# A change to a kernel

A Trainium2 kernel in raw Bass. Each change is traced through the code before it is run; then its result is given, and at the end why.

## The inputs

From the reference program:

~~~python
D_MODEL = 1024
BATCH = 1
SEQ = 512
DEPTH = 2
DEC_BATCH = 1
DEC_SEQ = 32
PAST_LEN = 512
CHUNK = 64
N_RET_HEADS = 4
RET_DK = 128
RET_DV = 256
RET_ROPE_THETA = 10000.0
N_DIFF_HEADS = 8
DIFF_HD = 64
DIFF_ROT = DIFF_HD // 4
ROPE_THETA = 500000.0
Q_BLOCK = 128
D_FF = 2816
CONV_W = 3
EPS = 1e-6
RET_QK = N_RET_HEADS * RET_DK
RET_V = N_RET_HEADS * RET_DV
DIFF_W = N_DIFF_HEADS * 2 * DIFF_HD
SPLITS = (RET_QK, RET_QK, RET_V, RET_V, DIFF_W, DIFF_W, DIFF_W, D_MODEL, D_MODEL)
IN_W = sum(SPLITS)
kernel_name = 'hybrid_retention_diffattn_streaming_step'
_drawn_inputs = setup_inputs
def setup_inputs(seed: int = 0) -> dict:
    key = jax.random.key(seed)
    ks = jax.random.split(key, 24)
    def nrm(k, shape, scale):
        return jax.random.normal(k, shape, jnp.float32) * scale
    return {
        'x_prompt': nrm(ks[0], (BATCH, SEQ, D_MODEL), 1.0),
        'x_sample': nrm(ks[1], (DEC_BATCH, DEC_SEQ, D_MODEL), 1.0),
        'cache_k': nrm(ks[2], (DEPTH, DEC_BATCH, PAST_LEN, N_DIFF_HEADS, 2 * DIFF_HD), 1.0),
        'cache_v': nrm(ks[3], (DEPTH, DEC_BATCH, PAST_LEN, N_DIFF_HEADS, 2 * DIFF_HD), 1.0),
        'state_ret': nrm(ks[4], (DEPTH, DEC_BATCH, N_RET_HEADS, RET_DK, RET_DV), 0.5),
        'state_conv': nrm(ks[5], (DEPTH, DEC_BATCH, CONV_W - 1, 2 * D_FF), 1.0),
        'norm1_g': 1.0 + nrm(ks[6], (DEPTH, D_MODEL), 0.05),
        'w_in': nrm(ks[7], (DEPTH, D_MODEL, IN_W), D_MODEL ** -0.5),
        'ret_norm_g': 1.0 + nrm(ks[8], (DEPTH, RET_DV), 0.05),
        'q_norm_g': 1.0 + nrm(ks[9], (DEPTH, DIFF_HD), 0.05),
        'k_norm_g': 1.0 + nrm(ks[10], (DEPTH, DIFF_HD), 0.05),
        'lambda_q1': nrm(ks[11], (DEPTH, DIFF_HD), 0.1),
        'lambda_k1': nrm(ks[12], (DEPTH, DIFF_HD), 0.1),
        'lambda_q2': nrm(ks[13], (DEPTH, DIFF_HD), 0.1),
        'lambda_k2': nrm(ks[14], (DEPTH, DIFF_HD), 0.1),
        'diff_norm_g': 1.0 + nrm(ks[15], (DEPTH, 2 * DIFF_HD), 0.05),
        'w_branch_a': nrm(ks[16], (DEPTH, RET_V, D_MODEL), RET_V ** -0.5),
        'w_branch_b': nrm(ks[17], (DEPTH, DIFF_W, D_MODEL), DIFF_W ** -0.5),
        'w_out': nrm(ks[18], (DEPTH, D_MODEL, D_MODEL), D_MODEL ** -0.5),
        'norm2_g': 1.0 + nrm(ks[19], (DEPTH, D_MODEL), 0.05),
        'w_up': nrm(ks[20], (DEPTH, D_MODEL, 2 * D_FF), D_MODEL ** -0.5),
        'conv_w': nrm(ks[21], (DEPTH, CONV_W, 2 * D_FF), CONV_W ** -0.5),
        'conv_b': nrm(ks[22], (DEPTH, 2 * D_FF), 0.02),
        'w_down': nrm(ks[23], (DEPTH, D_FF, D_MODEL), D_FF ** -0.5),
    }
def setup_inputs(seed=0):
    import zlib
    import numpy as np
    out = dict(_drawn_inputs(seed))
    spreads = {}
    factors = {'conv_b': 2.787}
    for name, (base, spread) in spreads.items():
        noise = np.random.default_rng([zlib.crc32(name.encode()), seed]).standard_normal(out[name].shape)
        drawn = base * np.exp(spread * noise) if base else spread * noise
        out[name] = __import__('jax').numpy.asarray(drawn.astype(out[name].dtype))
    for name, factor in factors.items():
        out[name] = (out[name] * factor).astype(out[name].dtype)
    return out
~~~

## The kernel

This version passes the check below. Parts that the changes do not touch are left out, as marked.

~~~python
from contextlib import ExitStack
import numpy as np
import concourse.bass as bass
from concourse import mybir
F32 = mybir.dt.float32
F32R = mybir.dt.float32r
ALU = mybir.AluOpType
ACT = mybir.ActivationFunctionType
AX = mybir.AxisListType.X
ds = bass.ds
P = 128
DEPTH = 2
D_MODEL = 1024
SEQ = 512
DEC = 32
PAST = 512
TOK = SEQ + DEC
HALF = TOK // 2
NT = SEQ // P
TILES = NT + 1
ROWS = [P] * NT + [DEC]
RET_HEADS, RET_DK, RET_DV = 4, 128, 256
DIFF_HEADS, DIFF_HD, DIFF_ROT = 8, 64, 16
HW = 2 * DIFF_HD
# ... lines 25 to 28 left out
UC = 256
# ... lines 30 to 62 left out
        np.eye(P, dtype=f), rc.reshape(P, -1), rs.reshape(P, -1), dc.reshape(P, -1), dsn.reshape(P, -1),
# ... lines 64 to 83 left out
        self.e, self.known, self.seen, self.handles = eng, known, seen, handles
# ... lines 85 to 111 left out
    def at(self, sem, key=None, k=None):
        if k is None:
            k = self.known.keys[(self.phase, sem, key)] if self.known else 1
        k = max(k, self.waited.get(sem, k))
        self.waited[sem] = k
        if self.known is None:
            return self.handles(sem), 1
        c = self.known
        if self.phase == "P":
            return self.handles(sem), k
        value = c.per.get("P", {}).get(sem, 0) + k
        if self.phase == "end":
            return self.handles(sem), value + DEPTH * c.layer(sem)
        value += c.start(self.phase).get(sem, 0)
        if c.layer(sem):
            value = self.layer * c.layer(sem) + value
        each = c.per.get(self.phase, {}).get(sem, 0)
        if self.index is not None and each:
            value = self.index * each + value
        return self.handles(sem), value
    def own(self):
        sem, k = self.last or (self.step, self.here.get(self.step, 0))
        return self.at(sem, k=k)
    def up(self, sem, key=None, n=1):
        self.here[sem] = self.here.get(sem, 0) + n
        if key is not None and self.first():
            assert (self.phase, sem, key) not in self.seen.keys, (self.phase, sem, key)
            self.seen.keys[(self.phase, sem, key)] = self.here[sem]
        if n == 1:
            self.last = (sem, self.here[sem])
        return self.handles(sem), n
# ... lines 143 to 148 left out
def program(nc, A, known):
    seen = Counts()
    handles = {}
    ctx = ExitStack()
    with ctx:
# ... lines 154 to 157 left out
        def sb(name, shape, dt=F32, stack=ctx):
            return stack.enter_context(nc.sbuf_tensor(name, shape, dt))
# ... lines 160 to 173 left out
        one = sb("one", [P, 1])
# ... lines 175 to 181 left out
        at = 0
# ... lines 183 to 186 left out
        ident = take(P)
# ... lines 188 to 221 left out
        with ExitStack() as s:
            qdT = sb("qdT", [P, 2, 2, SEQ], F32R, s)
            qs = sb("qs", [P, 2, P], F32, s)
            kdT = sb("kdT", [P, 2, 2, SEQ], F32R, s)
            kdS = sb("kdS", [P, 2, DEC], F32, s)
            vd = sb("vd", [P, TILES, UC], F32, s)
            rawk = sb("rawk", [P, TILES, UC], F32, s)
# ... lines 229 to 237 stand in the diff
            rinv = sb("rinv", [P, 4, 3], F32, s)
        osum = rt[0:DEC, 0, 0:HW]
        with ExitStack() as s:
# ... lines 241 to 250 left out
            decay = sb("decay", [P, SEQ], F32, s)
            oret = sb("oret", [P, KC, TILES, P], F32, s)
# ... lines 253 to 261 left out
            up = sb("up", [P, 2, 2, GP + 2], F32, s)
# ... lines 263 to 267 left out
        ps = ctx.enter_context(nc.psum_tensor("ps", [P, 4096], F32))
        BANK = dict(mm0=0, mm1=512, s0=1024, s0b=1536, s1=2048, s1b=2560, t=3072, o=3584)
# ... lines 270 to 276 left out
        def pv(bank, rows, n, off=0):
            return ps[0:rows, BANK[bank] + off:BANK[bank] + off + n]
# ... lines 279 to 281 left out
        def units(phase, l, i):
            def wide(k):
                return UNIT, A["w_units"][ds(l, 1), ds(k, 1), :, :].rearrange("a b p n -> p (a b n)")
            if phase == "D":
                return [wide(i * 4 + FIRST[phase] + q) for q in range(4)]
            if phase in GROUP:
                return [wide(FIRST[phase] + q) for q in range(FB)] + [
                    (DU, A["w_down_units"][ds(l, 1), ds(GROUP[phase] * KC + c, 1), :, :].rearrange("a b p n -> p (a b n)"))
# ... lines 290 to 294 left out
            return (j + (phase in ("D", "R", "G"))) % 2
        def column(l, v):
            return vecs[:, ds(l, 1), v:v + 1].rearrange("p a b -> p (a b)")
        NORM2, RET_G, NEXT_NORM1 = KC, 2 * KC, 2 * KC + 3
# ... lines 299 to 307 stand in the diff
            dst = A[f"new_{name}_sample"][ds(l, 1), 0, :, ds(i * 2, 2), :].rearrange("a s h d -> s a h d")
            e.dma_start(dst, buf[0:DEC, NT:TILES, :].rearrange("p c (h d) -> p c h d", h=2)).then_inc(
                *S.up("kv_out", (name, 4), n=16))
        def sync_program(S):
            e = S.e
            def load_unit(phase, j, what):
# ... lines 314 to 324 left out
                n, src = what
                s = slot(phase, j)
                for a in (0, n // 2):
                    e.dma_start(raw[:, s, a:a + n // 2], src[:, a:a + n // 2]).then_inc(*S.up(f"raw{s}", n=16))
            for c in range(0, KC, 2):
                e.dma_start(x[:, c, :], A["x"][c]).then_inc(*S.up(f"x_in{c}", "x", n=16))
                if c < 4:
                    a = c * UNIT // 4
                    e.dma_start(raw[:, 0, a:a + UNIT // 2], A["w_first"][0, :, a:a + UNIT // 2]).then_inc(*S.up(f"first{c // 2}", "in", n=16))
            e.dma_start(prob[:, :, 0:4 * DIFF_HD], A["lambdas"]).then_inc(*S.up("lambdas", "in", n=16))
            for l in S.layers():
                for phase, _ in ORDER:
                    for i in S.bodies(phase):
# ... lines 338 to 341 left out
                        if phase == "G":
                            us.append((UNIT, A["w_first"][ds(l + 1, 1), :, :].rearrange("b p n -> p (b n)")))
                        if phase == "D":
                            for j, what in enumerate(us):
                                load_unit(phase, j, what)
                                if j == 1:
                                    e.wait_ge(*S.at("o_ready", k=0))
# ... lines 349 to 356 stand in the diff
                            e.wait_ge(*S.at("act_free_mm0", ("v", 3)))
                            e.wait_ge(*S.at("dve_free_o", ("rest", "v")))
                            kv_store(S, e, l, i, "v", vd)
                        elif phase == "R":
                            for j, what in enumerate(us):
                                load_unit(phase, j, what)
                                if j == 1:
# ... lines 364 to 366 left out
                                    e.wait_ge(*S.at("act_free_t", k=0))
                                    e.wait_ge(*S.at("dve_free_t", k=0))
                                    e.wait_ge(*S.at("dve_free_o", k=0))
                                    e.wait_ge(*S.at("act_free_o", k=0))
                                if j % 3 == 1 and j < 11:
                                    h = j // 3
                                    e.wait_ge(*(S.at("dve_free_s1", ("snew", h - 1)) if h else S.at("dve_free_s1", k=0)))
                                    e.dma_start(decay[:, :], A["tab_decay"][:, h * SEQ:(h + 1) * SEQ]).then_inc(*S.up("decay_in", ("d", h), n=16))
                                    e.dma_start(sin[:, :], A["state_ret"][ds(l, 1), 0, h:h + 1]
# ... lines 376 to 379 left out
                        if phase == "G" and l == DEPTH - 1:
                            for n in range(1, 2 * KC):
                                if n % 2 or n == 2 * KC - 2:
                                    h = span(n % 2) if n >= 2 * KC - 2 else slice(0, TOK)
                                    e.wait_ge(*S.at(f"dve_free_{down_bank(n)}", ("x", n)))
                                    e.dma_start(A["y"][n // 2][:, h], x[:, n // 2, h]).then_inc(*S.up("y_out", n=16))
            e.wait_ge(*S.at("y_out", k=(KC + 1) * 16))
            e.wait_ge(*S.at("kv_out", k=0))
# ... lines 388 to 391 left out
        def pool_program(S):
# ... lines 393 to 401 left out
            def power(n, key, at=0, sem="dve_step"):
# ... lines 403 to 410 left out
            e.memset(mhalf[:, :], -0.5).then_inc(*S.up("pool_step"))
            e.memset(one[:, :], 1.0).then_inc(*S.up("pool_step", "one"))
            e.memset(sTs_x[:, :], 0.0).then_inc(*S.up("pool_step"))
            e.memset(qx[:, :], 0.0).then_inc(*S.up("pool_step"))
            for l in S.layers():
                for _ in S.bodies("S"):
# ... lines 417 to 420 left out
                    e.memset(rawq[:, NT, :], 0.0).then_inc(*S.up("pool_step", "zeroed"))
                    e.memset(rawk[:, NT, :], 0.0).then_inc(*S.up("pool_step"))
                    e.memset(vd[:, NT, :], 0.0).then_inc(*S.up("pool_step"))
                    e.memset(aTs[:, NT, :], 0.0).then_inc(*S.up("pool_step"))
                    e.memset(odif[:, NT, :], 0.0).then_inc(*S.up("pool_step"))
                    e.memset(nmax[:, :, :], 0.0).then_inc(*S.up("pool_step"))
                    e.wait_ge(*S.own())
                    e.memset(qs[:, :, :], 0.0).then_inc(*S.up("pool_step"))
# ... lines 429 to 439 left out
                        lo("D", 2, (1,))
                    lo("D", 3)
                    lo("D", 4)
# ... lines 443 to 448 stand in the diff
                            e.tensor_tensor(rsr[:, :], msr[:, :], mhalf[:, 0:TILES], ALU.pow).then_inc(*S.up("pool_step", ("rstd", "ret", h)))
                for _ in S.bodies("M"):
                    lo("M", 1)
# ... lines 452 to 464 left out
        def pe_program(S):
            e = S.e
            free = {}
            def acquire(bank, act=0, dve=0):
                if bank not in free:
                    free[bank] = {"act": 0, "dve": 0, "last": ("act", "dve")}
                b = free[bank]
                for who in b["last"]:
                    e.wait_ge(*S.at(f"{who}_free_{bank}", k=b[who]))
                b["last"] = tuple(w for w, n in (("act", act), ("dve", dve)) if n)
                b["act"] += act
                b["dve"] += dve
# ... lines 477 to 518 left out
            def spread(bank, other):
# ... lines 520 to 524 left out
                ins.then_inc(*S.up("s_ready", "spread"))
            def sample_products(bank, s):
                for c in range(KC):
                    rows = slice(DEC * (c % 4), DEC * (c % 4 + 1))
# ... lines 529 to 562 left out
            def feature_transposes(src, bank, key, act, dve):
# ... lines 564 to 566 left out
                ins.then_inc(*S.up("s_ready", key))
# ... lines 568 to 572 left out
            e.wait_ge(*S.at("pool_step", "one"))
            for _ in S.layers():
# ... lines 575 to 592 left out
                for p in S.bodies("D"):
                    start()
                    tile[0] = 1
                    def sample_added(m):
# ... lines 597 to 608 stand in the diff
                            e.wait_ge(*S.at("dve_step", ("rope", "q")))
                            for hh in range(2):
                                feature_transposes(lambda m: rawq[:, m, hh * P:(hh + 1) * P], f"s{hh}", ("q", hh), 1, 1)
                    n_unit(1, hl1, after=queries, banks=D_BANKS["v"])
                    filled = [0, None]
                    def fill(n):
                        for kind, t, c in FILL[filled[0]:filled[0] + n]:
# ... lines 616 to 620 left out
                            if c == 0 or kind == "s":
                                filled[1] = mm_bank()
                                acquire(filled[1], act=1, dve=int(kind == "s"))
# ... lines 624 to 646 left out
                        filled[0] += n
                    fill(FILL_FIRST)
                    for hh in range(2):
# ... lines 650 to 656 stand in the diff
                        bank = f"s{n % 2}"
                        if ib < NT:
                            acquire(bank, act=1)
# ... lines 660 to 665 left out
                            for i, (a, b) in enumerate(((0, 0), (0, 1), (1, 0))):
                                for c in range(2):
                                    rows = slice(c * DIFF_HD, (c + 1) * DIFF_HD)
                                    ins = e.matmul(pv(bank, P, keys, c * 512), qdT[rows, hh, a, ib * P:(ib + 1) * P],
# ... lines 670 to 679 stand in the diff
                        hh, ib = steps[n]
                        e.wait_ge(*S.at("dve_step", ("a", n)))
                        if ib < NT:
                            acquire("t", act=1)
                            for jb in range(ib + 1):
                                ins = e.transpose(pv("t", P, P, jb * P), prob[:, n % 2, jb * P:(jb + 1) * P], ident)
                            ins.then_inc(*S.up("t_ready", ("a", n)))
                        else:
                            acquire("t", act=2)
                            for c in range(TILES):
                                ins = e.transpose(pv("t", P, 2 * DEC, c * 2 * DEC),
                                                  prob[0:2 * DEC, n % 2, c * P:(c + 1) * P], ident[0:2 * DEC, 0:2 * DEC])
                            ins.then_inc(*S.up("t_ready", ("a", n)))
                    def values(n):
                        hh, ib = steps[n]
                        acquire("o", act=1, dve=int(ib == NT))
                        e.wait_ge(*S.at("act_free_t", ("aT", n)))
                        if ib < NT:
                            if n == 0:
                                e.wait_ge(*S.at("act_free_mm0", ("v", 3)))
                                e.wait_ge(*S.at("act_free_mm1", ("v", 2)))
                            for jb in range(ib + 1):
                                ins = e.matmul(pv("o", P, HW), aT[:, n % 2, jb * P:(jb + 1) * P],
                                               vd[:, jb, hh * HW:(hh + 1) * HW], start=(jb == 0), stop=(jb == ib))
                        else:
                            e.wait_ge(*S.at("dve_free_o", ("rest", "v")))
                            e.wait_ge(*S.at(f"cache_v{hh}", "in"))
                            for c in range(TILES):
                                v = vc_n[:, c, :] if c < NT else vd[:, NT, hh * HW:(hh + 1) * HW]
                                rows = slice(2 * DEC * (c % 2), 2 * DEC * (c % 2 + 1))
                                ins = e.matmul(ps[rows, BANK["o"]:BANK["o"] + HW], aTs[:, c, :], v, start=(c < 2), stop=(c >= NT - 1))
                        ins.then_inc(*S.up("o_ready", (hh, ib)))
# ... lines 712 to 714 left out
                    for n in range(10):
# ... lines 716 to 718 left out
                            scores(n + 2)
                        if n:
                            fill(FILL_SHARE[n])
# ... lines 722 to 729 stand in the diff
                    start()
                    tile[0] = 0
                    for hh in range(RET_HEADS):
# ... lines 733 to 746 left out
                        def rscores(jb):
# ... lines 748 to 758 left out
                            ins.then_inc(*S.up("s_ready", ("ret", hh, jb)))
                        def outs(ib):
# ... lines 761 to 774 left out
                            ins.then_inc(*S.up(("t_ready", "o_ready")[ib % 2], ("o", hh, ib)))
# ... lines 776 to 789 left out
                        ins.then_inc(*S.up("s_ready", ("rets", hh)))
# ... lines 791 to 799 left out
                        ins.then_inc(*S.up("s_ready", ("sfin", hh)))
                        acquire("t", act=1, dve=1)
                        e.wait_ge(*S.at("sin_in", ("s", hh)))
                        e.matmul(pv("t", P, RET_DV), sTs_x[:, :], rk[:, NT, :], start=True, stop=False)
                        e.matmul(pv("t", P, RET_DV), qx[:, :], sin[:, :], start=False, stop=True).then_inc(
                            *S.up("t_ready", ("os", hh)))
                        acquire("s1", dve=1)
                        e.matmul(pv("s1", P, RET_DV), kz_raw[:, NT, :], rk[:, NT, :], start=True, stop=True).then_inc(
                            *S.up("s_ready", ("snew", hh)))
                for _ in S.bodies("M"):
# ... lines 810 to 812 left out
                        for t in range(4):
                            if before:
                                before(t)
                            t_tile(j, t // 2, t % 2, X, act, dve, bank=M_BANKS[t], chunk=chunk, first=(t == 0))
# ... lines 817 to 822 stand in the diff
                        t_unit(j, hl1, dve=1, before=(lambda t, j=j: ret_chunk(4 * (j - 2) + t)) if j >= 2 else None)
                    def ret_ready(c, half):
                        if c == 0:
                            e.wait_ge(*S.at("dve_free_s1", ("lo", "ret", KC - 3)))
# ... lines 827 to 853 left out
                def feed_forward(phase):
# ... lines 855 to 863 left out
                    def conv_rows():
# ... lines 865 to 867 left out
                        ins.then_inc(*S.up("o_ready", "cs"))
# ... lines 869 to 918 left out
        def act_program(S):
            e = S.e
            def hi(phase, j, part):
# ... lines 922 to 934 left out
                e.activation(whi[:, s, a:b], raw[:, s, a:b], ACT.Copy).then_inc(*S.up("hi_ready", ("hi", j, part)))
# ... lines 936 to 938 left out
            def rest_copy(bank, key, prev, scaled=True):
# ... lines 940 to 942 left out
                src = ps[DEC:2 * DEC, BANK[bank]:BANK[bank] + UC]
                e.activation(rest[:, :], src, ACT.Copy, scale=rs1[DEC:2 * DEC, NT:TILES] if scaled else 1.0).then_inc(
# ... lines 945 to 981 left out
            for l in S.layers():
# ... lines 983 to 993 left out
                for p in S.bodies("D"):
# ... lines 995 to 999 left out
                    def key_tile(m):
                        e.wait_ge(*S.at("mm_ready", ("N", 0, m)))
                        e.activation(rawk[:, m, :], pv(D_BANKS["k"][m], P, UC), ACT.Copy, scale=rs1[:, m:m + 1]).then_inc(
                            *S.up(f"act_free_{D_BANKS['k'][m]}", ("k", m)))
                    if p == 0:
                        e.wait_ge(*S.at("kv_out", k=0))
# ... lines 1006 to 1013 left out
                    for u, (name, buf) in enumerate((("k", rawk), ("v", vd))):
# ... lines 1015 to 1020 left out
                        for m in TILE_ORDER:
# ... lines 1022 to 1029 left out
                            elif m < NT:
                                e.wait_ge(*S.at("mm_ready", ("N", u, m)))
                                e.activation(buf[:, m, :], pv(bank, P, UC), ACT.Copy, scale=rs1[:, m:m + 1]).then_inc(
# ... lines 1033 to 1036 left out
                            if u == 1 and m == (3 if p == 0 else 2):
                                e.wait_ge(*S.at("pool_step", k=0))
                                for hh in range(2):
                                    e.wait_ge(*S.at("s_ready", ("q", hh)))
                                    for c in range(2):
                                        rows = slice(c * DIFF_HD, (c + 1) * DIFF_HD)
# ... lines 1043 to 1047 left out
                    def take_filled(n):
                        for kind, tt in filled_at(n):
# ... lines 1050 to 1052 left out
                            if kind == "g":
# ... lines 1054 to 1056 left out
                                e.activation(mer[:, ds(p * 2 + tt // 2, 1), (tt % 2) * HALF:(tt % 2 + 1) * HALF].rearrange("p a b -> p (a b)"),
                                             pv(bank, P, HALF), ACT.Copy).then_inc(*S.up(f"act_free_{bank}", ("ga", tt)))
# ... lines 1059 to 1061 left out
                            elif kind == "q":
                                bank = f"mm{tt % 2}"
                                e.wait_ge(*S.at("mm_ready", ("N", 3, tt)))
                                if tt == 0:
                                    e.wait_ge(*S.at("s_ready", ("q", 1)))
                                e.activation(rawq[:, tt, :], pv(bank, P, UC), ACT.Copy, scale=rs1[:, tt:tt + 1]).then_inc(
# ... lines 1068 to 1071 left out
                    def exps(n):
# ... lines 1073 to 1075 left out
                        if n >= 2:
                            e.wait_ge(*S.at("t_ready", ("a", n - 2)))
                        e.wait_ge(*S.own())
                        if ib < NT:
                            k = (ib + 1) * P
                            for c in range(2):
                                src = pv(f"s{b}", P, k, c * 512)
# ... lines 1083 to 1092 left out
                    def turn(n):
                        hh, ib = steps[n]
                        e.wait_ge(*S.at("t_ready", ("a", n)))
                        if n >= 2:
                            e.wait_ge(*S.at("o_ready", steps[n - 2]))
                        e.wait_ge(*S.own())
                        if ib < NT:
                            e.activation(aT[:, n % 2, 0:(ib + 1) * P], pv("t", P, (ib + 1) * P), ACT.Copy).then_inc(
                                *S.up("act_free_t", ("aT", n)))
                        else:
                            v = pv("t", P, TILES * 2 * DEC).rearrange("p (c n) -> p c n", c=TILES)
                            e.activation(aTs[:, 0:NT, :], v[:, 0:NT, :], ACT.Copy).then_inc(*S.up("act_free_t"))
                            e.activation(aTs[0:DEC, NT, :], v[0:DEC, NT, :], ACT.Copy).then_inc(
                                *S.up("act_free_t", ("aT", n)))
                    def out(n):
                        hh, ib = steps[n]
                        r = ROWS[ib]
                        e.wait_ge(*S.at("o_ready", (hh, ib)))
                        e.wait_ge(*S.own())
                        if ib < NT:
                            e.activation(odif[0:r, ib, ds(p * 2 * HW + hh * HW, HW)], pv("o", r, HW), ACT.Copy, scale=rinv[0:r, n % 4, 0:1]).then_inc(
                                *S.up("act_free_o", key=("o", n)))
                        else:
                            e.activation(osum, ps[DEC:2 * DEC, BANK["o"]:BANK["o"] + HW], ACT.Copy).then_inc(*S.up("act_free_o", key=("o", n)))
                    take_filled(-1)
                    for hh in range(2):
                        e.wait_ge(*S.at("s_ready", ("k", hh)))
                        e.activation(kdT[:, hh, 0, :], pv(f"s{hh}", P, SEQ), ACT.Copy).then_inc(
# ... lines 1121 to 1136 stand in the diff
                            out(n - 1)
                        if n + 2 < 10:
# ... lines 1139 to 1145 stand in the diff
                    prev = None
                    t = 0
                    for s in ("dve_step", "s_ready", "o_ready", "t_ready", "dve_free_t", "dve_free_o", "dve_free_s0", "dve_free_s1", "dve_free_mm0",
                              "dve_free_mm1", "kv_out"):
                        e.wait_ge(*S.at(s, k=0))
                    e.wait_ge(*S.at("osum_done", "osum"))
                    def scale_ret(hh, m):
                        r = ROWS[m]
                        v = oret[0:r, 2 * hh:2 * hh + 2, m, :]
                        e.wait_ge(*S.at("dve_step", ("rsr", hh)))
                        e.activation(v, v, ACT.Copy, scale=rsr[0:r, m:m + 1]).then_inc(
                            *S.up("act_step", key=("oret", hh) if m == NT else None))
                    for hh in range(RET_HEADS):
                        for u in range(3):
                            if hh == 0 and u == 0:
                                continue
                            for m in TILE_ORDER:
# ... lines 1163 to 1165 left out
                                if m == NT and hh and u == 0:
                                    e.wait_ge(*S.at("dve_step", ("kz", hh - 1)))
                                    e.wait_ge(*S.at("s_ready", ("qk", hh - 1, 1)))
                                if m == NT and hh and u == 1:
                                    e.wait_ge(*S.at("s_ready", ("snew", hh - 1)))
# ... lines 1171 to 1177 left out
                                if m < NT:
                                    e.wait_ge(*S.at("mm_ready", ("N", j, m)))
                                    if u == 2:
# ... lines 1181 to 1183 left out
                                        for jb in ((0, 1), (2, 3), (), ())[m]:
                                            o, n = SOFF[jb], SEQ - jb * P
                                            e.wait_ge(*S.at(("dve_free_s0", "dve_free_s1")[jb // 2], ("sT", hh, jb)))
                                            e.activation(sT_hi_part(jb), sT_raw[:, o:o + n], ACT.Copy).then_inc(*S.up("act_step", key=("sT", hh, jb)))
                                    else:
                                        e.activation((rk[:, m, :], vrh[:, 0, m, :])[u], pv(bank, P, UC), ACT.Copy, scale=rs1[:, m:m + 1]).then_inc(
# ... lines 1190 to 1207 left out
                            if u == 1:
                                for v, dst in ((0, qrT[:, 0, :]), (1, krT[:, :])):
                                    e.wait_ge(*S.at("s_ready", ("qk", hh, v)))
                                    e.wait_ge(*S.own())
                                    e.activation(dst, pv(f"s{v}", P, (TOK, TILES * P)[v]), ACT.Copy).then_inc(
                                        *S.up(f"act_free_s{v}", ("qk", hh, v)))
                                e.wait_ge(*S.at("dve_step", ("kz", hh)))
                                e.activation(kzh[:, :, :], kz_raw[:, 0:NT, :], ACT.Copy).then_inc(*S.up("act_step", key=("kzh", hh)))
                        e.wait_ge(*S.at("s_ready", ("sfin", hh)))
                        if hh:
                            e.wait_ge(*S.at("st_out0", ("st", hh - 1)))
# ... lines 1219 to 1221 left out
                        e.activation(sout[:, 0, :], pv("s0", P, RET_DV), ACT.Copy).then_inc(*S.up("act_free_s0", ("sfin", hh)))
                        squares(S, e, hh, NT)
                        for b, (name, w, key) in enumerate((("state_ret_prompt", "act_free_s0", ("sfin", hh)),
                                                            ("state_ret_sample", "dve_free_s1", ("snew", hh)))):
                            e.wait_ge(*S.at(w, key))
                            e.dma_start(A[name][ds(l, 1), 0, hh:hh + 1].rearrange("a h d e -> d (a h e)"),
                                        sout[:, b, :]).then_inc(*S.up(f"st_out{b}", ("st", hh), n=16))
                    for m in range(TILES):
                        scale_ret(RET_HEADS - 1, m)
                for _ in S.bodies("M"):
                    for j in range(16):
                        kind = j // 4
                        if kind == 0:
                            for tt in range(4):
# ... lines 1236 to 1241 left out
                                if j >= 2:
                                    c = 4 * (j - 2) + tt
                                    g = column(l, RET_G + c % 2)
                                    e.wait_ge(*S.at("s_ready", ("ret", c)))
                                    e.wait_ge(*S.at("dve_step", ("ssd", 1)))
                                    e.wait_ge(*S.own())
                                    e.activation(hl2[:, c, 0, :], pv(f"s{c % 2}", P, TOK), ACT.Copy, scale=g).then_inc(
# ... lines 1249 to 1263 left out
                        elif kind == 1:
# ... lines 1265 to 1267 left out
                            for c in (2 * u, 2 * u + 1):
                                e.wait_ge(*S.at("s_ready", ("dif", c)))
# ... lines 1270 to 1395 left out
        def dve_program(S):
            e = S.e
            def mean(n, width, key, at=0, sums=None, sem="dve_step"):
# ... lines 1399 to 1462 left out
                e.tensor_tensor(v[:, 0:2, :], v[:, 0:2, :], v[:, 2:4, :], ALU.mult).then_inc(*S.up("dve_step"))
                e.wait_ge(*S.own())
                e.tensor_reduce(lam_sum[:, 2 * l:2 * l + 2], v[:, 0:2, :], AX, ALU.add).then_inc(*S.up("lam_ready"))
            for l in S.layers():
# ... lines 1467 to 1484 left out
                    e.tensor_tensor(lam[:, l:l + 1], lam[:, l:l + 1], lamc[:, l:l + 1], ALU.subtract).then_inc(*S.up("dve_step"))
# ... lines 1486 to 1488 left out
                    e.tensor_copy(sgn[DEC:2 * DEC, l:l + 1], lam[0:DEC, l:l + 1]).then_inc(*S.up("dve_step"))
                    e.wait_ge(*S.own())
                    e.tensor_tensor(gd[:, l:l + 1], vecs[:, l, 18:19], lamc[:, 2 + l:3 + l], ALU.mult).then_inc(*S.up("dve_step"))
# ... lines 1492 to 1496 left out
                    e.tensor_scalar(hr[:, :], rs1[:, :], 0.5, None, ALU.mult).then_inc(*S.up("dve_step"))
# ... lines 1498 to 1504 left out
                        ins.then_inc(*(S.up("dve_step") if g else S.up(sem, key)))
                for p in S.bodies("D"):
# ... lines 1507 to 1531 left out
                        e.tensor_tensor(t1, x2, s, ALU.mult).then_inc(*S.up("dve_step"))
                        e.wait_ge(*S.own())
                        e.tensor_tensor(t2, x1, s, ALU.mult).then_inc(*S.up("dve_step"))
                        e.wait_ge(*S.own())
                        e.tensor_tensor(x1, x1, c, ALU.mult).then_inc(*S.up("dve_step"))
                        e.wait_ge(*S.own())
                        e.tensor_tensor(x2, x2, c, ALU.mult).then_inc(*S.up("dve_step"))
                        e.wait_ge(*S.own())
                        e.tensor_tensor(x1, x1, t1, ALU.subtract).then_inc(*S.up("dve_step"))
                        e.wait_ge(*S.own())
                        e.tensor_tensor(x2, x2, t2, ALU.add).then_inc(*S.up("dve_step", key=("rope", name)))
# ... lines 1543 to 1590 left out
                    def combine(n):
# ... lines 1592 to 1594 left out
                        if n >= 4:
                            e.wait_ge(*S.at("act_free_o", ("o", n - 4)))
                        e.wait_ge(*S.own())
                        if ib < NT:
# ... lines 1599 to 1601 left out
                            e.scalar_tensor_tensor(out=rinv[:, n % 4, 2:3], in0=sums[:, b, 0:1], scalar=lam[:, ds(lreg, 1)], in1=rinv[:, n % 4, 1:2], op0=ALU.mult, op1=ALU.mult).then_inc(
# ... lines 1603 to 1619 left out
                    for n in range(10):
                        combine(n)
                        if n == NT + 2:
                            e.wait_ge(*S.at("act_free_o", ("o", NT)))
# ... lines 1624 to 1626 left out
                        if ("s", 0) in filled_at(n - 1):
                            e.wait_ge(*S.at("s_ready", ("q", 1)))
                            sample_sum(rawq[0:DEC, NT, :], "mm1", ("N", 3, 4), "q'")
                for _ in S.bodies("R"):
                    e.wait_ge(*S.at("act_free_o", k=0))
                    sum_of_sample(2 * 4 - 1, "osum_done", "osum")
                    for hh in range(RET_HEADS):
# ... lines 1634 to 1641 left out
                        if hh:
                            e.wait_ge(*S.at("t_ready", ("os", hh - 1)))
# ... lines 1644 to 1654 left out
                        if hh:
                            e.wait_ge(*S.at("s_ready", ("snew", hh - 1)))
                        e.wait_ge(*S.own())
                        e.tensor_tensor(t1, x2, s, ALU.mult).then_inc(*S.up("dve_step"))
                        e.wait_ge(*S.own())
                        e.tensor_tensor(t2, x1, s, ALU.mult).then_inc(*S.up("dve_step"))
                        e.wait_ge(*S.own())
                        e.tensor_tensor(x1, x1, c, ALU.mult).then_inc(*S.up("dve_step"))
                        value_lo(0)
                        e.wait_ge(*S.own())
                        e.tensor_tensor(x2, x2, c, ALU.mult).then_inc(*S.up("dve_step"))
                        value_lo(1)
                        e.wait_ge(*S.own())
                        e.tensor_tensor(x1, x1, t1, ALU.subtract).then_inc(*S.up("dve_step"))
                        e.wait_ge(*S.own())
                        e.tensor_tensor(x2, x2, t2, ALU.add).then_inc(*S.up("dve_step", key=("rope", hh)))
# ... lines 1671 to 1675 left out
                        e.wait_ge(*S.at("s_ready", ("qk", hh, 1)))
# ... lines 1677 to 1679 left out
                        e.tensor_tensor(qx[:, 0:DEC], pv("s0", P, DEC, SEQ), xi[:, head, :], ALU.mult).then_inc(
# ... lines 1681 to 1698 left out
                        def decayed(jb):
                            n = SEQ - jb * P
                            bank = ("s0", "s1")[jb // 2]
                            e.wait_ge(*S.at("s_ready", ("ret", hh, jb)))
# ... lines 1703 to 1707 left out
                        def gated(ib):
                            bank = "to"[ib % 2]
                            r = ROWS[ib]
                            key = ("o", hh, ib) if ib < NT else ("os", hh)
                            e.wait_ge(*S.at(f"{'to'[ib % 2]}_ready", key))
                            e.wait_ge(*S.own())
# ... lines 1714 to 1722 stand in the diff
                            e.wait_ge(*S.own())
                            e.tensor_tensor(rest[:, :], ps[g * DEC:(g + 1) * DEC, BANK[bank]:BANK[bank] + UC], rest[:, :], ALU.add).then_inc(
                                *S.up("dve_step"))
# ... lines 1726 to 1741 left out
                        e.wait_ge(*S.at("s_ready", ("rets", hh)))
# ... lines 1743 to 1759 left out
                        e.wait_ge(*S.at("s_ready", ("snew", hh)))
                        e.wait_ge(*S.at("sin_in", ("s", hh)))
                        e.wait_ge(*(S.at("st_out1", ("st", hh - 1)) if hh else S.at("st_out1", k=0)))
# ... lines 1763 to 1768 left out
                        e.wait_ge(*S.at("act_free_t", ("os", hh)))
# ... lines 1770 to 1772 left out
                        e.wait_ge(*S.at("pool_step", ("rstd", "ret", hh)))
                        e.tensor_tensor(rsr[:, :], rsr[:, :], rs1[:, :], ALU.mult).then_inc(*S.up("dve_step", key=("rsr", hh)))
                for _ in S.bodies("M"):
                    e.wait_ge(*S.at("act_free_o", k=0))
                    e.wait_ge(*S.at("act_free_t", k=0))
# ... lines 1778 to 1783 left out
                    def scale_dif(q, m0, m1):
                        if m0 == 0:
                            e.wait_ge(*S.at("pool_step", ("rstd", f"dif{q}")))
# ... lines 1787 to 1881 left out
                def feed_forward(phase):
# ... lines 1883 to 1886 left out
                    def evict(j, s, half):
# ... lines 1888 to 1893 left out
                        else:
                            e.tensor_tensor(up[:, j % 2, s, 2 + HALF:2 + SEQ], pv(bank, P, SEQ - HALF), spread_rstd[:, HALF:SEQ], ALU.mult).then_inc(
                                *S.up(f"dve_free_{bank}"))
                            e.tensor_tensor(up[:, j % 2, s, 4 + SEQ:4 + TOK], pv(bank, P, DEC, SEQ - HALF), spread_rstd[:, SEQ:TOK], ALU.mult).then_inc(
# ... lines 1898 to 1947 left out
                    for n in range(2 * KC):
# ... lines 1949 to 1954 left out
                        else:
                            v = x[:, c, HALF:SEQ]
                            e.tensor_tensor(v, v, pv(bank, P, SEQ - HALF), ALU.add).then_inc(*S.up(f"dve_free_{bank}"))
                            v = x[:, c, SEQ:TOK]
                            e.tensor_tensor(v, v, pv(bank, P, DEC, SEQ + 2 - HALF), ALU.add).then_inc(*S.up(f"dve_free_{bank}", ("x", n)))
                        if phase == "G" and l < DEPTH - 1:
                            norm_behind(n, lambda c: column(l, NEXT_NORM1 + c), False)
                        if n == 2:
                            e.wait_ge(*S.at("o_ready", "cs"))
# ... lines 1964 to 1976 left out
        with nc.Block() as block:
# ... lines 1978 to 1987 left out
            def _(e):
                act_program(Stream(e, "act", known, seen, sem))
            @block.vector
# ... lines 1991 to 1997 stand in the diff
         ("new_k_sample", (DEPTH, 1, DEC, DIFF_HEADS, HW)), ("new_v_sample", (DEPTH, 1, DEC, DIFF_HEADS, HW)),
# ... lines 1999 to 2004 stand in the diff
    units = []
    def query(p):
        return wi[:, :, COL["qd"] + p * UC:COL["qd"] + (p + 1) * UC]
    def query_key(h):
        return np.concatenate([wi[:, :, COL[n] + h * P:COL[n] + (h + 1) * P] for n in ("qr", "kr")], axis=2)
# ... lines 2010 to 2018 left out
    for n in ("w_branch_a", "w_branch_b", "w_out"):
        units += [inputs[n][:, :, u * UC:(u + 1) * UC] for u in range(4)]
    for j in range(FT):
        units.append(np.concatenate([wu[:, :, j * P:(j + 1) * P], wu[:, :, D_FF + j * P:D_FF + (j + 1) * P]], axis=2))
# ... lines 2023 to 2027 left out
    rows = np.concatenate([inputs["x_prompt"][0], inputs["x_sample"][0]], axis=0)
# ... lines 2029 to 2038 left out
        np.concatenate([columns(a) for a in vectors + conv] + [copies("q_norm_g", "k_norm_g")], axis=2))
# ... lines 2040 to 2042 left out
def kernel(**inputs):
    import concourse.bacc as _bacc
    from concourse.bass_utils import run_bass_kernel_spmd
    arrays = lay_out(inputs)
# ... lines 2047 to 2057 left out
~~~

## The check

Each version is built for the chip and then run in the instruction-level simulator with its race detector on. The run must end, and the outputs must be finite and agree with the reference within bounds. A version can fail by a data race, a semaphore race, a deadlock, NaN or inf, wrong values, a read of memory that it has not written, or a refusal by the build. The simulator fills memory that was never written with NaN and refuses most reads of bytes that still belong to an earlier tile. The race detector takes semaphore waits and drains, with what follows from them, as order. Queue order serves between TensorE's matmuls and transposes, except in the row-tile case below; on another engine it does not order a compute instruction's write after an earlier compute instruction's read, whatever the distance. It also counts as data races, when nothing orders them, two engines on one PSUM bank and 32-partition quadrant, reads included; two matmuls from different row tiles of one tiling mode into one bank and quadrant; and two Pool instructions in which different Q7 cores both read or both write the same 16 partitions, the cores being counted from each operand's start partition. A wait on an engine's compute instruction covers its earlier compute instructions. Most reads of SBUF or PSUM bytes last written under another tensor's name are refused, padding included.

## Change 1, to the kernel above

~~~diff
--- before.py
+++ after.py
@@ -229,9 +229,8 @@
             prob = sb("prob", [P, 2, 1024], F32, s)
             aT = sb("aT", [P, 2, SEQ], F32, s)
             rt = sb("rt", [P, 2, TILES * 4 * 8], F32, s)
-            kc_n = sb("kc_n", [P, NT, HW], F32, s)
+            kcT = sb("kcT", [P, 2, PAST], F32, s)
             vc_n = sb("vc_n", [P, NT, HW], F32, s)
-            kcT = sb("kcT", [P, SEQ], F32, s)
             aTs = sb("aTs", [P, TILES, 2 * DEC], F32, s)
             nmax = sb("nmax", [P, 2, 2], F32, s)
             sums = sb("sums", [P, 2, 2], F32, s)
@@ -299,9 +298,12 @@
         CUT = [(c, None) for c in range(KC - 1)] + [(KC - 1, 0), (KC - 1, 1)]
         def span(part):
             return slice(0, TOK) if part is None else slice(part * HALF, (part + 1) * HALF)
-        def cache_load(S, e, l, i, hh, name):
-            src = A[f"cache_{name}"][ds(l, 1), 0, :, ds(i * 2 + hh, 1), :].rearrange("a (c p) h d -> p (a c h) d", p=P)
-            e.dma_start({"k": kc_n, "v": vc_n}[name][:, :, :], src).then_inc(*S.up(f"cache_{name}{hh}", "in", n=16))
+        def cached_keys(S, e, l, i, hh):
+            e.dma_start(kcT[:, hh, :], A["cache_k"][ds(l, 1), ds(i * 2 + hh, 1), :, :].rearrange("a h d t -> d (a h t)")).then_inc(
+                *S.up(f"cache_k{hh}", "in", n=16))
+        def cached_values(S, e, l, i, hh):
+            src = A["cache_v"][ds(l, 1), 0, :, ds(i * 2 + hh, 1), :].rearrange("a (c p) h d -> p (a c h) d", p=P)
+            e.dma_start(vc_n[:, :, :], src).then_inc(*S.up(f"cache_v{hh}", "in", n=16))
         def kv_store(S, e, l, i, name, buf):
             dst = A[f"new_{name}_prompt"][ds(l, 1), 0, :, ds(i * 2, 2), :].rearrange("a (c p) h d -> p (a c) h d", p=P)
             e.dma_start(dst, buf[:, 0:NT, :].rearrange("p c (h d) -> p c h d", h=2)).then_inc(*S.up("kv_out", (name, 0), n=16))
@@ -349,8 +351,9 @@
                                     e.wait_ge(*S.at("t_ready", k=0))
                                     e.wait_ge(*S.at("pool_step", k=0))
                                     e.wait_ge(*S.at("act_free_o", k=0))
-                                    cache_load(S, e, l, i, 0, "k")
-                                    cache_load(S, e, l, i, 0, "v")
+                                    for hh in range(2):
+                                        cached_keys(S, e, l, i, hh)
+                                    cached_values(S, e, l, i, 0)
                             e.wait_ge(*S.at("dve_step", ("rope", "k")))
                             kv_store(S, e, l, i, "k", rawk)
                             e.wait_ge(*S.at("act_free_mm1", ("v", 2)))
@@ -443,6 +446,14 @@
                 for _ in S.bodies("R"):
                     for j in range(1, UNITS["R"] + 1):
                         lo("R", j)
+                        if j == 1:
+                            for s in ("s_ready", "o_ready", "t_ready", "kv_out", "act_step", "act_free_t", "act_free_o",
+                                      "act_free_mm0", "act_free_mm1", "dve_step", "dve_free_o"):
+                                e.wait_ge(*S.at(s, k=0))
+                            for rows in (slice(DEC, 2 * DEC), slice(2 * DEC, P)):
+                                e.wait_ge(*S.own())
+                                e.memset(oret[rows, :, NT, :], 0.0).then_inc(*S.up("pool_step"))
+                            e.wait_ge(*S.own())
                         if j % 3 == 2:
                             h = j // 3
                             e.wait_ge(*S.at("dve_step", ("ms", "ret", h)))
@@ -597,12 +608,6 @@
                         if D_BANKS["k"][m] == "o":
                             e.wait_ge(*S.at("osum_done", "osum"))
                     n_unit(0, hl1, before=sample_added, banks=D_BANKS["k"])
-                    def cached_keys(hh):
-                        e.wait_ge(*S.at(f"cache_k{hh}", "in"))
-                        acquire("t", act=1)
-                        for c in range(NT):
-                            ins = e.transpose(pv("t", P, P, c * P), kc_n[:, c, :], ident)
-                        ins.then_inc(*S.up("t_ready", ("kc", hh)))
                     def queries(m):
                         if m == (3 if p == 0 else 1):
                             e.wait_ge(*S.at("tables", k=0))
@@ -650,7 +655,6 @@
                         if hh == 0:
                             e.wait_ge(*S.at("dve_step", ("rope", "k")))
                         feature_transposes(lambda m: rawk[:, m, hh * P:(hh + 1) * P], f"s{hh}", ("k", hh), 1, 1)
-                    cached_keys(0)
                     steps = [(hh, ib) for hh in range(2) for ib in range(TILES)]
                     def scores(n):
                         hh, ib = steps[n]
@@ -670,10 +674,10 @@
                                                    kdT[rows, hh, b, 0:keys], start=(i == 0), stop=(i == 2))
                         else:
                             acquire(bank, act=1)
-                            e.wait_ge(*S.at("act_free_t", ("kc", hh)))
+                            e.wait_ge(*S.at(f"cache_k{hh}", "in"))
                             e.wait_ge(*S.at("act_step", ("qs", 1, 1)))
                             st = qs[:, hh, :]
-                            e.matmul(pv(bank, P, PAST), st, kcT[:, :], start=True, stop=True)
+                            e.matmul(pv(bank, P, PAST), st, kcT[:, hh, :], start=True, stop=True)
                             ins = e.matmul(pv(bank, P, DEC, PAST), st, kdS[:, hh, :], start=True, stop=True)
                         ins.then_inc(*S.up("s_ready", ("s", n)))
                     def weighted(n):
@@ -722,8 +726,6 @@
                         weighted(n)
                         if n:
                             values(n - 1)
-                        if n == 5:
-                            cached_keys(1)
                     fill(len(FILL) - filled[0])
                     values(9)
                 for _ in S.bodies("R"):
@@ -817,6 +819,7 @@
                     def ret_chunk(c):
                         if c == 0:
                             e.wait_ge(*S.at("act_step", k=0))
+                            e.wait_ge(*S.at("pool_step", k=0))
                         feature_transposes(lambda m: oret[:, c, m, :], f"s{c % 2}", ("ret", c), 1, 1)
                     spread("s0", "s0b")
                     for j in range(4):
@@ -1121,16 +1124,9 @@
                             *S.up("act_step", key=("khi", hh)))
                         e.activation(kdS[:, hh, :], pv(f"s{hh}", P, DEC, SEQ), ACT.Copy).then_inc(
                             *S.up(f"act_free_s{hh}", ("k", hh)))
-                    e.wait_ge(*S.at("t_ready", ("kc", 0)))
-                    e.activation(kcT[:, :], pv("t", P, PAST), ACT.Copy).then_inc(*S.up("act_free_t", ("kc", 0)))
-                    cache_load(S, e, l, p, 1, "k")
                     exps(0)
                     exps(1)
                     for n in range(10):
-                        if n == 6:
-                            e.wait_ge(*S.at("t_ready", ("kc", 1)))
-                            e.wait_ge(*S.own())
-                            e.activation(kcT[:, :], pv("t", P, PAST), ACT.Copy).then_inc(*S.up("act_free_t", ("kc", 1)))
                         take_filled(n)
                         turn(n)
                         if n:
@@ -1139,7 +1135,7 @@
                             exps(n + 2)
                         if n == 5:
                             e.wait_ge(*S.at("o_ready", (0, NT)))
-                            cache_load(S, e, l, p, 1, "v")
+                            cached_values(S, e, l, p, 1)
                     take_filled(10)
                     out(9)
                 for _ in S.bodies("R"):
@@ -1714,9 +1710,6 @@
                             g = oret[0:r, 2 * head:2 * head + 2, ib, :]
                             e.tensor_tensor(g, pv(bank, r, RET_DV).rearrange("p (t d) -> p t d", t=2), g, ALU.mult).then_inc(
                                 *S.up(f"dve_free_{bank}", key))
-                        if hh == 0:
-                            e.wait_ge(*S.own())
-                            e.memset(oret[:, :, NT, :], 0.0).then_inc(*S.up("dve_step"))
                         bank = f"mm{(t0 + 9) % 2}"
                         e.wait_ge(*S.at(f"act_free_{bank}", ("rest", "N", 3 * hh + 1, 4)))
                         for g in (2, 3):
@@ -1991,7 +1984,7 @@
             def _(e):
                 dve_program(Stream(e, "dve", known, seen, sem))
     return seen
-_INS = ["cache_k", "cache_v", "state_ret"]
+_INS = ["cache_v", "state_ret"]
 _OUTS = [("y", (KC, P, TOK)),
          ("new_k_prompt", (DEPTH, 1, SEQ, DIFF_HEADS, HW)), ("new_v_prompt", (DEPTH, 1, SEQ, DIFF_HEADS, HW)),
          ("state_ret_prompt", (DEPTH, 1, RET_HEADS, RET_DK, RET_DV)), ("state_conv_prompt", (DEPTH, 1, 2, 2 * D_FF)),
@@ -1999,6 +1992,7 @@
          ("state_ret_sample", (DEPTH, 1, RET_HEADS, RET_DK, RET_DV)), ("state_conv_sample", (DEPTH, 1, 2, 2 * D_FF))]
 def lay_out(inputs):
     arrays = {n: np.ascontiguousarray(inputs[n]) for n in _INS}
+    arrays["cache_k"] = np.ascontiguousarray(inputs["cache_k"][:, 0].transpose(0, 2, 3, 1))
     def packed(a):
         return a.reshape(DEPTH, -1, P, a.shape[-1]).transpose(0, 2, 1, 3).reshape(DEPTH, P, -1)
     wi, wu, wd = inputs["w_in"], inputs["w_up"], inputs["w_down"]
~~~

### Trace

1. The hunks in order:
 - Stack: `kc_n` and the 2 KiB `kcT` go. `kcT [P, 2, PAST]` takes their place, before `vc_n`.
 - Helpers: `cache_load` splits into `cached_keys` (both heads, semaphores `cache_k0` and `cache_k1`) and `cached_values`.
 - Sync D: both key heads and value head 0 load at `j == 1`.
 - Pool R: after `lo("R", 1)` come eleven waits and two memsets of `oret[32:64, :, NT, :]` and `oret[64:128, :, NT, :]`.
 - PE D: the key transposes through bank `t` go. `scores` waits on `cache_k{hh}` and reads `kcT[:, hh, :]`.
 - PE M: `ret_chunk` adds a wait on `pool_step`.
 - ACT D: two copies into `kcT` and the key load go. The value load is renamed.
 - DVE R: the memset of `oret[:, :, NT, :]` goes.
 - Host: `cache_k` is transposed.

2. Space and offsets. Before: `kc_n` 4·128·4 = 2048 B, `vc_n` 2048 B, `kcT` 2048 B. After: `kcT` 2·512·4 = 4096 B, `vc_n` 2048 B. Both total 6144 B, so `aTs` and everything after it keep their addresses. Only the last 2 KiB changes writer, from ACT to a DMA into `vc_n`.

3. Layout. `inputs["cache_k"][:, 0]` is (2, 512, 8, 128), and `transpose(0, 2, 3, 1)` gives (2, 8, 128, 512). The slice `[ds(l, 1), ds(i * 2 + hh, 1), :, :]` has four dims, and `"a h d t -> d (a h t)"` gives 128 partitions by 512. The old path put token c·128+p in column c·128+p of row d, the same matrix. Whether the DRAM declaration follows the array's new shape lies in left-out lines. The removal from `_INS` and the new entry of the same name in `arrays` agree. The operand is F32, as before, on the matmul's moving side with N = 512, one bank.

4. Can the DMA into `kcT` for body p+1 overtake readers in body p? The readers are `scores(4)` and `scores(9)`. The loads stand after `o_ready` with k=0, and the last `o_ready` of a body is `values(9)`, issued after `scores(9)`. The Trainium skill's tensor-engine page states that matmuls start and complete in program order, so that increment covers both reads. Head 1 has its own half of `kcT`, so it may load early.

5. For p = 0 the bytes may hold a feed-forward tensor. Sync waits on `o_ready`, `t_ready`, `pool_step` and `act_free_o` before loading. The `pool_step` value includes S-phase Pool memsets of neighbouring aliased buffers such as `aTs`, whose own waits are in left-out lines 417 to 420. Which other tensor sits under the last 2 KiB is also unseen. The first 4 KiB already took DMAs behind exactly these waits, which bounds the doubt to that tail. Nothing printed shows an uncovered access.

6. Semaphores of the loads. `cache_k1` was incremented from ACT's queue and is now incremented from Sync's, 16 per body, once. PE waits for `("in")` at n = 4 for head 0 and n = 9 for head 1. The next body's increment comes only after `values(9)`, hence after both waits. `cache_v1` keeps its `o_ready (0, NT)` guard. No two pending loads share a semaphore.

7. What did the removed wait `act_free_t ("kc", hh)` cover besides `kcT`? It stood behind ACT's copies into `kdS`. `scores(4)` now does `acquire("s0", act=1)`, which waits for ACT's release of s0 from `exps(2)`. ACT issues `exps(2)` after both `kdS` copies, and a wait on an engine's compute instruction covers its earlier compute instructions. `qs` still has `act_step ("qs", 1, 1)`. Closed by the acquire.

8. Bank `t`. Among the attention steps, the first D user is now `weighted(0)`. Both sides lost the same two trips (`acquire("t", act=1)` and the `act_free_t` increments), and the counts are recorded rather than written by hand. The initial `last` of ("act", "dve") still guards the first use. `exps(0)` loses a preceding wait, but the reads of `prob` by `weighted(8)` and `weighted(9)` of the earlier body were met by ACT in `turn(8)` and `turn(9)`.

9. Pool memset against D tensors under the same bytes. PE's last D instruction, `values(9)`, is in `o_ready`. ACT's last, `out(9)`, is in `act_free_o`. Stores are in `kv_out`. The cache loads are ordered through PE's waits. DVE's `combine(9)` carries `dve_step ("a", 9)`, awaited by `weighted(9)`. Could a later DVE access slip past? The candidates are `sample_sum` and `sum_of_sample`, which work on `0:DEC` rows.

10. In particular, `osum` is `rt[0:DEC, 0, 0:HW]` and DVE reads it in R by `sum_of_sample(2 * 4 - 1, "osum_done", "osum")`. Pool does not wait for `osum_done`. The memsets start at partition 32, so even if the offsets overlap, the partitions do not. That closes it both for the race and for the name of the bytes.

11. Does Pool stall the machine? All awaited values are those at the start of R. D needs units up to `lo("D", 4)`, already issued, and `lo("R", 1)` precedes the waits. None of the awaited increments needs `lo("R", 2)`. No cycle.

12. Legality. Start 32 with 32 partitions and start 64 with 64 stay within quadrant bounds. Pool writes SBUF only. The two memsets touch different partitions, and `S.own()` lies between them. The GPSIMD page warns that consecutive Pool instructions are no barrier between cores; the waits serve here.

13. Readers of the zeros: `feature_transposes` on `oret[:, c, m, :]` in M, with m = NT reading all 128 rows. `ret_chunk(0)` waits for `pool_step` k=0 at M, which includes both memsets. Rows 0 to 31 lose their zero fill. They take the sample gates and products: `gated` multiplies in place over `oret[0:r, ...]` with r = 32, so the gate must already be stored there, for heads 0 to 3 and so all eight c. The store itself is in left-out lines, after the old memset's place, so the old zeros could not have been its values.

14. The removed DVE memset also took a `dve_step`. The following `S.own()` waits use the last recorded increment, and keyed counts are re-recorded. Nothing dangles.

15. Weighed: no printed line fails. The riskiest new access is the Pool memset over aliased `oret` bytes while DVE may still read `osum`. It is closed by `slice(DEC, 2 * DEC)` and `slice(2 * DEC, P)` together with the eleven waits. A remaining doubt is an unseen alias under the new `vc_n` tail, which would be a data race. The forecast is a pass.

Verdict before the run: it passes the check (chance of passing: 80 in 100).

### Result

The version passed the check. It also gave the right result on a Trainium2 chip.

## Why change 1 passed

A near version failed with a data race:

~~~text
RaceCondition: Serialization hazard (Pool instruction with Q7 core 0 writing SBUF partitions 64-79 then Pool instruction with Q7 core 4 writing SBUF partitions 64-79): the earlier instruction is Pool instruction #63 and engine Pool is only synchronized with Pool instructions through #62 when the current instruction issues; two Q7 cores both reading, or both writing, the same 16 SBUF partitions at the same time can corrupt data and hang the Pool engine (seen on trn2 hardware). Make the Pool engine wait for the earlier instruction's completion before it issues the current one.
Earlier instruction:
[cut]
~~~

From that version to this one:

~~~diff
--- before.py
+++ after.py
@@ -454,4 +454,5 @@
                                 e.wait_ge(*S.own())
                                 e.memset(oret[rows, :, NT, :], 0.0).then_inc(*S.up("pool_step"))
+                            e.wait_ge(*S.own())
                         if j % 3 == 2:
                             h = j // 3
~~~

The place most easily broken is the pair of new Pool memsets. The message gives the deciding rule: two Q7 cores both writing the same 16 partitions need a wait between them. The check's statement adds that cores are counted from the operand's start partition.

`e.memset(oret[rows, :, NT, :], 0.0)` starts at 32, then at 64. In the second, core 0 writes 64-79. An instruction starting at partition 0 gives those partitions to core 4.

The near version lacked only the `e.wait_ge(*S.own())` after the loop. Its message names core 0 then core 4 on 64-79, with Pool synchronized only through #62. So #63 is the second memset; the `S.own()` inside the loop covered its predecessor. The later instruction is cut; it is likely the first of `lo("R", 2)`, since `j % 3 == 2` is false at `j == 1`. The body of `lo` is left out.

In this version the trailing wait holds Pool until the second memset completes. The `S.own()` before the first memset does the same after `lo("R", 1)`. The GPSIMD page agrees that consecutive Pool instructions are no barrier between cores. The removed DVE memset had no Q7 cores, so the old kernel needed no such wait. This version was right on the chip; the near version on a chip is not run.

The trace in hindsight. Step 12 came nearest to the deciding point but was incomplete: it rested on "`S.own()` lies between them", although 32-63 and 64-127 do not overlap. The reported hazard lies between the second memset and the next Pool instruction; a like one would lie between `lo("R", 1)` and the first memset if `lo` starts at partition 0. The trailing `S.own()` is not in step 1's list and is weighed nowhere. Step 15 picked the `osum` alias as riskiest instead.

Steps 5, 8, 9, 10 and 13 rested partly on left-out lines: the aliases, `D_BANKS` (which decides whether `weighted(0)` is the first D user of bank `t`), the bodies of `sample_sum` and `sum_of_sample`, and the gate store. The pass settles, for the simulated run, the doubt over the `vc_n` tail and the rows 0 to 31 that lost their zero fill.

To carry over. When a Pool instruction with a start partition other than 0 is added between Pool instructions that start at 0, map the Q7 cores from each start partition and look for a wait on both sides, before it and after it.
